# Two-layer token mixer with three gated recurrent branches and feed-forward blocks

A Trainium2 kernel in raw Bass, and a series of changes to it. Each change is traced through the code, then its result is given.

The kernel keeps the activations `X` for 544 tokens in SBUF and runs two layers, each with two feed-forward blocks around a mixer of three recurrent branches. The sync queue streams weight pieces into `raw`, GpSimd splits each into `Wh` and `Wl`, and TensorE forms each dense tile in one of two PSUM slots from three products. The engines follow one list, `ORDER`, in which `weave` places dense tiles and branch tiles between the scan steps; scan products use `SA` and `SB`. ScalarE evaluates the table functions and issues state DMAs, and VectorE does the elementwise work. Semaphore counts such as `tile_done`, `slot_free`, `act_step` and `dve_step` order the engines, and `Chain` orders instructions within one engine.

## The inputs

The reference program's inputs, by name, type and shape:

~~~text
x_prompt: float32 [1, 512, 1024]
x_sample: float32 [8, 4, 1024]
state_hgrn: float32 [2, 8, 4, 128, 128]
state_gla: float32 [2, 8, 4, 64, 128]
state_mlstm_C: float32 [2, 8, 4, 128, 128]
state_mlstm_n: float32 [2, 8, 4, 128]
state_mlstm_m: float32 [2, 8, 4]
ffn1_norm: float32 [2, 1024]
ffn1_w_up: float32 [2, 1024, 5632]
ffn1_w_down: float32 [2, 2816, 1024]
mix_norm: float32 [2, 1024]
w_in: float32 [2, 1024, 8728]
hgrn_lb_raw: float32 [2, 512]
hgrn_out_norm: float32 [2, 128]
gla_w_gate_lr: float32 [2, 16, 256]
gla_b_gate: float32 [2, 256]
gla_out_norm: float32 [2, 128]
mlstm_b_i: float32 [2, 4]
mlstm_b_f: float32 [2, 4]
mlstm_out_norm: float32 [2, 128]
w_branch: float32 [2, 3, 512, 1024]
w_out: float32 [2, 1024, 1024]
ffn2_norm: float32 [2, 1024]
ffn2_w_up: float32 [2, 1024, 5632]
ffn2_w_down: float32 [2, 2816, 1024]
final_norm: float32 [1024]
~~~

## The kernel

This version passes the check below. Parts that the changes do not touch are left out, as marked.

~~~python
import numpy as np
from contextlib import ExitStack
import concourse.bass as bass
from concourse import mybir
F32, F32R, U8 = mybir.dt.float32, mybir.dt.float32r, mybir.dt.uint8
ALU = mybir.AluOpType
ACT = mybir.ActivationFunctionType
P = 128
D_MODEL, D_FF, DEPTH = 1024, 2816, 2
SEQ, DEC_B, DEC_T = 512, 8, 4
SMP = DEC_B * DEC_T
TOK = SEQ + SMP
HALF = TOK // 2
KT = D_MODEL // P
HEADS, CH = 4, 128
NCH = SEQ // CH
LEVELS = 7
S_LEVELS = 2
EPS = 1e-6
FF_BLOCK = 8
FF_TILES = D_FF // P
FF_LAST = FF_TILES - 2 * FF_BLOCK
FFN_TILES = 2 * FF_TILES + 3 * KT
HQ, HF, HI, HG, SMALL, GQ, GK, GV, GG = 0, 4, 8, 12, 16, 17, 19, 21, 25
MIX_TILES = 102
MIX_PIECES = 90
MIX_T0 = MIX_P0 = FFN_TILES
FFN2_T0, FFN2_P0 = MIX_T0 + MIX_TILES, MIX_P0 + MIX_PIECES
TILES, PIECES = FFN2_T0 + FFN_TILES, FFN2_P0 + FFN_TILES
G0, B0, ML, G1, B1, G2, B2, WO = (29, 29), (37, 37), (45, 41), (61, 57), (69, 65), (77, 69), (85, 77), (93, 81)
ONE = 1
RING = 2
RAW = 2
assert TILES % 2 == 0 and PIECES % 2 == 0 and RING == RAW == 2
PG = {"next ffn1": 0, "mix": 8, "ffn2": 16}
P_HN, P_BG, P_BI, P_BF, P_LR = 24, 27, 29, 30, 31
NPAR = P_LR + 256
C_ID, C_DIAG, C_NEG = 0, 128, 256
C_NEGS = C_NEG + 128
C_SEL = C_NEGS + 32
C_BM = C_SEL + 512
NCONST = C_BM + 8
def scan_steps(br):
    if br < 2:
        s = [(("v", br, 0), 2), (("v", br, 1), 2), (("d", br, 0), 2), (("d", br, 1), 4)]
        s += [(("lv", br, l), 7) for l in range(1, LEVELS + 1)]
        s += [(("k", br, 0), 3), (("k", br, 1), 1), (("u", br, 0), 7)]
    else:
        s = [(("v", br, 0), 2), (("v", br, 1), 2)] + [(("a", br, h), 6) for h in range(HEADS)]
        s += [(("k", br, 0), 7), (("k", br, 1), 2), (("u", br, 0), 7), (("un", br, 0), 5), (("ns", br, 0), 1)]
    for h in range(HEADS):
        s += [(("m", br, h), 3)] if br == 2 else []
        s += [(("o", br, h), 8 if br == 2 else 4), (("z", br, h), 8)]
    return s
def weave(tiles, steps, keep=2):
    out, n, spent = [], 0, 0
    parts = []
    for t in tiles:
        parts += [("part", t[1], 0), ("tile", t[1], 1)] if t[0] == "tile" else [t]
    total = sum(w for _, w in steps)
    for s, w in steps:
        out.append(s)
        spent += w
        upto = round(spent * (len(parts) - keep) / total)
        out += parts[n:upto]
        n = upto
    return out + parts[n:]
def mixer_order():
    def group(t0, t1):
        return [("tile", t, 0) for t in range(t0, t1)]
    def branch(b):
        return [("branch", b, m) for m in range(KT)]
    scan0 = scan_steps(0)
    return (group(0, HG) + weave(group(HG, SMALL + 1), scan0[:6], 0)
            + [("rows", 0, 0), ("stab", 0, 0)] + group(GQ, GV) + [("exps", 0, 0), ("cols", 0, 0)]
            + weave(group(GV, G0[0]) + group(G0[0], B0[0]), scan0[6:])
            + weave(branch(0) + group(ML[0], G1[0]), scan_steps(1))
            + weave(group(G1[0], B1[0]) + branch(1) + group(G2[0], B2[0]), scan_steps(2), 4)
            + branch(2) + [("out", 0, 0)])
ORDER = mixer_order()
ONE_SIDED = ("tile", "part", "branch", "out", "stab", "exps")
STEP_NO = {s: i for i, s in enumerate([s for s in ORDER if s[0] not in ONE_SIDED])}
NSTEPS = len(STEP_NO)
def piece_of(t):
    for t0, p0 in (WO, G2, G1, ML):
        if t >= t0:
            return p0 + t - t0
    return t
class Chain:
    def __init__(self, eng, sem):
        self.eng, self.sem, self.base, self.n = eng, sem, ONE, 0
    def did(self, ins):
        ins.then_inc(self.sem, 1)
        self.n += 1
    def sync(self):
        self.eng.wait_ge(self.sem, self.base + self.n)
    def link(self, ins):
        self.did(ins)
        self.sync()
    def loop(self, reg, per):
        outer = Chain(self.eng, self.sem)
        outer.base, outer.n = self.base, self.n
        self.base, self.n = self.base + self.n + reg * per, 0
        return outer
    def end(self, outer, per, times):
        self.sync()
        assert self.n <= per, self.n
        if self.n < per:
            self.eng.sem_inc(self.sem, per - self.n)
        self.base, self.n = outer.base, outer.n + per * times
def build(nc, wst, xT, par_d, lb_d, const_d, lvm_d, fg_d, st_h, st_g, st_c, st_n, st_m,
          yT, p_h, p_g, p_c, p_n, s_h, s_g, s_c, s_n, s_m, x_keep):
    ctx = ExitStack()
    with ctx:
        top = [(nc.sbuf_base + 31) // 32 * 32]
        def sb(name, shape, dt=F32, at=None):
            size = 1 if dt == U8 else 4
            for d in shape[1:]:
                size *= d
            if at is None:
                at = top[0]
                top[0] += (size + 31) // 32 * 32
            return nc.alloc_sbuf_tensor_at(name, shape, dt, offset=at), at
        X, _ = sb("X", [P, KT, TOK])
        Hh, _ = sb("Hh", [P, KT, TOK], F32R)
        Hl, _ = sb("Hl", [P, KT, TOK], F32R)
        raw, _ = sb("raw", [P, RAW, 1024])
        Wh, _ = sb("Wh", [P, RING, 1024], F32R)
        Wl, _ = sb("Wl", [P, RING, 1024], F32R)
        const, _ = sb("const", [P, NCONST])
        ones, _ = sb("ones", [P, P])
        par, _ = sb("par", [P, NPAR])
        parL, _ = sb("parL", [P, DEPTH, 31])
        lvm, _ = sb("lvm", [P, LEVELS * P], U8)
        lbs, _ = sb("lbs", [P, DEPTH, 4])
        lbc, _ = sb("lbc", [P, 8])
        lbt, _ = sb("lbt", [P, 24])
        fg, _ = sb("fg", [P, KT])
        epsc, _ = sb("epsc", [P, 1])
        tmp, tmp_at = sb("tmp", [P, 6, TOK])
        vblk, _ = sb("vblk", [SMP, 1024], at=tmp_at + 3 * TOK * 4)
        dec, _ = sb("dec", [P, HEADS, NCH])
        decs, _ = sb("decs", [P, HEADS, DEC_B])
        wrow, _ = sb("wrow", [P, TOK])
        colG, _ = sb("colG", [P, 16])
        colW, _ = sb("colW", [P, 16])
        colS, _ = sb("colS", [SMP, 8])
        nst, nst_at = sb("nst", [SMP + HEADS, P])
        nS, _ = sb("nS", [P, SMP])
        nP, _ = sb("nP", [P, HEADS, NCH])
        nO, _ = sb("nO", [P, SMP + HEADS])
        nOt, _ = sb("nOt", [SMP + HEADS, P], at=nst_at)
        m0, _ = sb("m0", [HEADS, DEC_B])
        mO, _ = sb("mO", [HEADS, 1 + DEC_B])
# ... lines 155 to 172 left out
        SETS = [setA, setB, setA]
# ... lines 174 to 177 left out
        KB = [kbuf[:, :, :], R1[1][:, 2:4, :], R1[2]]
        KTOK = [R1[0], R1[1][:, 0:2, :], kbuf[:, :, :]]
        OB = [R1[0], kbuf[:, :, :], kbuf[:, :, :]]
        OH = [oh[0], oh[1], oh[0]]
        OL = [olo[0], olo[1], olo[0]]
        dps = [ctx.enter_context(nc.psum_tensor(f"dense{i}", [P, 2, 512], F32)) for i in range(2)]
        SA = ctx.enter_context(nc.psum_tensor("SA", [P, 2, 512], F32))
        SB = ctx.enter_context(nc.psum_tensor("SB", [P, 2, 512], F32))
        def sem(name):
            return ctx.enter_context(nc.semaphore(name))
# ... lines 188 to 206 left out
        pe_step, dve_step, act_step = sem("pe_step"), sem("dve_step"), sem("act_step")
        step_began = sem("step_began")
        split_began = sem("split_began")
        dve_began = sem("dve_began")
        row_x = sem("row_x")
        row_y = sem("row_y")
        row_e = sem("row_e")
        st_upd = sem("st_upd")
        m_in = sem("m_in")
        st_in = [sem("st_in0"), sem("st_in1")]
        st_out = [sem("st_out0"), sem("st_out1")]
        st_mem = sem("st_mem")
        d_exp, e_exp, d_abs = sem("d_exp"), sem("e_exp"), sem("d_abs")
        h_rs, h_of, h_hi, h_lo = sem("h_rs"), sem("h_of"), sem("h_hi"), sem("h_lo")
        br_sig = sem("br_sig")
        mg_f, mg_hi, mg_lo = sem("mg_f"), sem("mg_hi"), sem("mg_lo")
        x_back = sem("x_back")
        y_ready, y_out = sem("y_ready"), sem("y_out")
        out_sem = sem("out_sem")
        ident = const[:, C_ID:C_ID + 128]
        diag = const[:, C_DIAG:C_DIAG + 128]
        def mask(l):
            return lvm[:, (l - 1) * P:l * P]
        def halves(ap):
            return ap.rearrange("p (a b) -> p a b", a=2)
        def f32(ap):
            return ap.bitcast(F32)
        def kt(br, h):
            return h // 2 if br == 1 else h
        def st_no(br, h):
            return h if br == 0 else 4 + h // 2 if br == 1 else 6 + h
        block = ctx.enter_context(nc.Block())
        @block.sync
        def _(sp):
            sp.sem_inc(raw_free, RAW)
            with sp.Fori(0, DEPTH * PIECES // 2) as it:
                for j in range(2):
                    sp.wait_ge(raw_free, it * 2 + (j + 1))
                    sp.dma_start(raw[:, j, :], wst[it * 2 + j, :, :]).then_inc(raw_in[j], 16)
        @block.gpsimd
        def _(pool):
            pool.sem_inc(w_used, RING - 1)
            with pool.Fori(0, DEPTH * PIECES // 2) as it:
                for j in range(2):
                    pool.wait_ge(raw_in[j], it * 16 + 16)
                    pool.wait_ge(w_used, it * 2 + (j + 1))
                    pool.sem_inc(split_began, 1)
                    pool.tensor_scalar(Wh[:, j, :], raw[:, j, :], 1.0, 0.0, ALU.mult, ALU.add).then_inc(glink, 1)
                    pool.wait_ge(glink, it * 4 + (2 * j + 1))
                    pool.tensor_tensor(Wl[:, j, :], raw[:, j, :], f32(Wh[:, j, :]), ALU.subtract).then_inc(glink, 1)
                    pool.wait_ge(glink, it * 4 + (2 * j + 2))
                    pool.sem_inc(w_ready, 1)
                    pool.sem_inc(raw_free, 1)
        @block.tensor
        def _(pe):
            def dense(p, t, ring, slot, use, hi, lo, k0, nk, first=None, part=None):
                if part != 1:
                    pe.wait_ge(w_ready, p + 1)
                    pe.wait_ge(slot_free[slot], ONE + use)
                for k in range(nk) if part is None else range(part * nk // 2, (part + 1) * nk // 2):
                    if first is not None:
                        pe.wait_ge(first[0], first[1] + (k + 1))
                    w0 = (k0 + k) * 128
                    for n, (w, x) in enumerate(((Wh, hi), (Wh, lo), (Wl, hi))):
                        for a in range(2):
                            mm = pe.matmul(dps[slot][:, a, 0:HALF], w[:, ring, w0:w0 + 128],
                                           x[:, k, a * HALF:(a + 1) * HALF],
                                           start=(k == 0 and n == 0), stop=(k == nk - 1 and n == 2))
                    if k == 0 and k0 == 0:
                        pe.wait_ge(tile_done, ONE + t)
                        pe.sem_inc(w_used, 1)
                if part != 0:
                    mm.then_inc(tile_done, 1)
            def rms(n):
                pe.wait_ge(ssq_ready, n + 1)
                for a in range(2):
                    mm = pe.matmul(SB[:, a, 0:HALF], ones[:, :], tmp[:, 3, a * HALF:(a + 1) * HALF],
                                   start=True, stop=True)
                mm.then_inc(rms_sum, 1)
            def ffn(L, t0, p0, norm_no, which):
                hi, lo = ((Hh, Hl), (Mh, Ml))[which]
                def up(off, j, i, first=None):
                    u = L * (TILES // 2) + (t0 + off) // 2 + i * 2 + j // 2
                    dense(L * PIECES + (p0 + off + j) + i * 4, L * TILES + (t0 + off + j) + i * 4,
                          j % RING, j % 2, u, hi, lo, 0, KT, first)
                for b, nf in enumerate((FF_BLOCK, FF_BLOCK, FF_LAST)):
# ... lines 293 to 302 left out
                    with pe.Fori(0, 2) as i:
                        for j in range(4):
                            u = L * (TILES // 2) + (t0 + off + 2 * nf) // 2 + i * 2 + j // 2
                            dense(L * PIECES + (p0 + off + 2 * nf + j) + i * 4,
                                  L * TILES + (t0 + off + 2 * nf + j) + i * 4, j % RING, j % 2, u,
                                  Ah, Al, 0, nf, (ffn_lo, hidden) if j == 0 else None)
            def tile(L, t, hi, lo, nk=KT, p=None, k0=0, first=None, part=None):
                g = MIX_T0 + t
                p = piece_of(t) if p is None else p
                dense(L * PIECES + (MIX_P0 + p), L * TILES + g, (MIX_P0 + p) % RING, g % 2, L * (TILES // 2) + g // 2,
                      hi, lo, k0, nk, first, part)
            def sample_products(br):
                for hh in range(HEADS):
                    mm = pe.matmul(SB[0:SMP, 0, hh * SMP:(hh + 1) * SMP], KB[br][:, kt(br, hh), SEQ:TOK],
                                   R0[br][:, hh, SEQ:TOK], start=True, stop=True)
                return mm
            def tpose(out, in_, idn):
                return pe.transpose(out, in_, idn)
            def step(L, s):
# ... lines 322 to 327 left out
                Q, K, V = R0[br], KB[br], R2[br]
# ... lines 329 to 466 left out
            def sel(q, h):
                return const[32 * q:32 * q + 4, C_SEL + h * 128:C_SEL + (h + 1) * 128]
# ... lines 469 to 490 left out
                pe.sem_inc(tile_done, 1)
                ffn(L, FFN2_T0, FFN2_P0, L * 3 + 2, 1)
            rms(3 * DEPTH)
        @block.scalar
        def _(act):
            ch = Chain(act, alink)
            act.sem_inc(alink, ONE)
            act.sem_inc(act_step, ONE)
            act.sem_inc(slot_free[0], ONE)
            def act_norm(n, L=None):
                act.wait_ge(rms_sum, n + 1)
                ch.sync()
                ch.link(act.activation(halves(tmp[:, 2, :]), SB[:, :, 0:HALF], ACT.Ln, bias=epsc[:, :],
                                       scale=1.0 / D_MODEL))
                act.activation(tmp[:, 2, :], tmp[:, 2, :], ACT.Exp, scale=-0.5).then_inc(rs_ready, 1)
                if L is None:
                    return
                for k in range(KT):
                    act.wait_ge(norm_h, L * KT + (k + 1))
                    act.activation(Hh[:, k, :], tmp[:, k % 2, :], ACT.Copy).then_inc(norm_hi, 1)
            def ffn(L, t0, norm_no, which):
                act_norm(norm_no)
                for b, nf in enumerate((FF_BLOCK, FF_BLOCK, FF_LAST)):
                    off = b * 24
                    with act.Fori(0, nf // 2) as i:
                        for j in range(2):
                            f = L * (2 * FF_TILES) + (which * FF_TILES + b * FF_BLOCK + j) + i * 2
                            use = L * (TILES // 2) + ((t0 + off) // 2 + j + 1) + i * 2
                            act.wait_ge(slot_free[0], ONE + use)
                            act.activation(tmp[:, 4 + j, :], tmp[:, 4 + j, :], ACT.Silu).then_inc(silu_done, 1)
                            act.wait_ge(ffn_prod, f + 1)
                            act.activation(Ah[:, bass.ds(i * 2 + j, 1), :], tmp[:, j:j + 1, :],
                                           ACT.Copy).then_inc(ffn_hi, 1)
                if which:
                    for m in range(KT):
                        use = L * (TILES // 2) + (t0 + off + 2 * nf + m) // 2 + 1
                        scaled_hi(Hh, m, 0, m % 2, use)
            def scaled_hi(dst, m, g0, slot, use):
                act.wait_ge(slot_free[slot], ONE + use)
                act.activation(dst[:, m, :], X[:, m, :], ACT.Copy,
                               scale=par[:, g0 + m:g0 + m + 1]).then_inc(norm_hi, 1)
            def tile_wait(L, t):
                act.wait_ge(tile_done, ONE + L * TILES + (MIX_T0 + t + 1))
            def tile(L, t):
# ... lines 535 to 537 left out
                if t in range(HQ, HF) or t in range(HG, SMALL) or t in range(GG, G0[0]):
                    tile_wait(L, t)
                    act.wait_ge(free, ONE + L * (TILES // 2) + (MIX_T0 + t) // 2)
                    act.activation(halves(tmp[:, t % 2, :]), ps, ACT.Sigmoid).then_inc(sig_done, 1)
                elif t in range(HF, HI):
                    tile_wait(L, t)
                    act.activation(halves(R1[0][:, t - HF, :]), ps, ACT.Sigmoid).then_inc(sig_done, 1)
                    act.activation(halves(kbuf[:, t - HF, :]), ps, ACT.Sigmoid, scale=-1.0).then_inc(free, 1)
                elif t in range(GQ, GK):
                    tile_wait(L, t)
# ... lines 548 to 553 left out
                elif t in range(HI, HG) or t in range(GK, GG) or t in range(ML[0], ML[0] + 12):
# ... lines 555 to 562 left out
                    else:
                        u = t - ML[0]
                        dst = (R0, R1, R2)[u // 4][2][:, u % 4, :]
                        if u // 4 == 1:
                            scale = float(P) ** -0.5
                    act.activation(halves(dst), ps, ACT.Copy, scale=scale).then_inc(free, 1)
                elif t in range(ML[0] + 12, G1[0]):
                    tile_wait(L, t)
                    act.activation(halves(R3[2][:, t - ML[0] - 12, :]), ps, ACT.Sigmoid).then_inc(free, 1)
                elif t >= G0[0]:
                    m = [t - g[0] for g in (G0, G1, G2) if 0 <= t - g[0] < KT][0]
                    tile_wait(L, t)
                    act.activation(halves(gates[:, m, :]), ps, ACT.Sigmoid).then_inc(free, 1)
            def dma_state(L, i, store):
                if i < 4:
                    d, v = (s_h, st_h), (lambda a: a[L, :, i, :, :].rearrange("b d v -> d b v"))
                elif i < 6:
                    d, v = (s_g, st_g), (lambda a: a[L, :, i - 4, :, :].rearrange("b d v -> d b v"))
                else:
                    d, v = (s_c, st_c), (lambda a: a[L, :, i - 6, :, :].rearrange("b d v -> d b v"))
                if store:
                    act.dma_start(v(d[0]), sst[i % 2][:, :, :]).then_inc(st_out[i % 2], 16)
                else:
                    act.dma_start(sst[i % 2][:, :, :], v(d[1])).then_inc(st_in[i % 2], 16)
            def exps(L):
                act.wait_ge(row_x, L + 1)
                ch.did(act.activation(wrow[32:36, :], rows[0:4, 1, :], ACT.Exp))
                ch.did(act.activation(wrow[64:68, :], rows[0:4, 3, :], ACT.Exp, scale=-1.0))
                ch.link(act.activation(rows[0:4, 5, :], rows[0:4, 0, :], ACT.Exp))
                act.sem_inc(row_e, 1)
            def step(L, s):
# ... lines 594 to 598 left out
                if kind == "rows":
# ... lines 600 to 606 left out
                    ch.link(act.activation(setB[:, 6:8, :], setB[:, 4:6, :], ACT.Exp, scale=-1.0))
                    act.activation(setB[:, 6:8, :], setB[:, 6:8, :], ACT.Ln, bias=1.0).then_inc(la_2, 1)
                    act.wait_ge(la_3, L * 1 + 1)
                    ch.did(act.activation(setB[:, 4:6, :], setB[:, 4:6, :], ACT.Exp, scale=1.0 / 16))
                    ch.link(act.activation(rows[0:4, 2, :], rows[0:4, 2, :], ACT.Exp, scale=-1.0))
                    act.activation(rows[0:4, 2, :], rows[0:4, 2, :], ACT.Ln, bias=1.0).then_inc(row_y, 1)
                elif kind == "v":
                    ch.did(act.activation(V[:, 2 * h:2 * h + 2, 0:SEQ], SA[:, :, :], ACT.Copy))
                    ch.did(act.activation(vts[:, 2 * h:2 * h + 2, :].rearrange("p a b -> p (a b)"),
                                          SB[0:SMP, 0, 0:2 * P], ACT.Copy))
                elif kind == "a":
                    act.wait_ge(d_exp, (L * HEADS + h) + 1)
                    act.activation(att[:, h, 0:SEQ], att[:, h, 0:SEQ], ACT.Exp).then_inc(e_exp, 1)
                    act.activation(att[0:SMP, h, SEQ:TOK], att[0:SMP, h, SEQ:TOK], ACT.Exp).then_inc(e_exp, 1)
                elif kind == "k":
                    nt = 2 if br == 1 else 4
                    if h == 0:
                        for i in range(nt):
# ... lines 625 to 630 left out
                            elif i % 2 == 0:
                                ch.did(act.activation(Tk[:, i:i + 2, 0:SEQ], src[:, :, :], ACT.Copy))
                    elif br == 2:
                        for i in range(nt):
                            ch.did(act.activation(kts[:, i, :], SA[0:SMP, 0, i * P:(i + 1) * P], ACT.Copy,
                                                  scale=colS[:, 4 + i:5 + i]))
                    else:
                        ch.did(act.activation(kts[:, 0:nt, :].rearrange("p a b -> p (a b)"),
                                              SA[0:SMP, 0, 0:nt * P], ACT.Copy))
                elif kind == "ns":
                    ch.link(act.activation(nOt[:, :], SA[0:SMP + HEADS, 0, 0:P], ACT.Copy))
                    act.dma_start(s_n[L, :, :], nOt[0:SMP, :]).then_inc(out_sem, 16)
                    act.dma_start(p_n[L, :, :], nOt[SMP:SMP + HEADS, :]).then_inc(out_sem, 16)
                elif kind == "m":
                    ch.did(act.activation(tmp[:, 3, 0:SEQ], SA[:, 0, :], ACT.Copy))
                    ch.did(act.activation(tmp[:, 3, SEQ:TOK], SA[:, 1, 0:SMP], ACT.Copy))
                elif kind == "o":
                    if h == 0:
                        act.wait_ge(dve_step, ONE + L * NSTEPS + (STEP_NO[("u", br, 0)] + 1))
                        for i in range(2 if br == 1 else 4):
                            dst = (p_h, p_g, p_c)[br]
                            act.dma_start(dst[L, i, :, :], K[:, i, 3 * CH:4 * CH]).then_inc(out_sem, 16)
                    if br == 2:
                        act.activation(tmp[:, 5, 0:SEQ], SB[:, 0, :], ACT.Abs).then_inc(d_abs, 1)
                        act.activation(tmp[:, 5, SEQ:TOK], SB[:, 1, 0:SMP], ACT.Abs).then_inc(d_abs, 1)
                    if br < 2:
                        ch.did(act.activation(O[:, h, 0:SEQ], SA[:, 0, :], ACT.Copy))
                        ch.did(act.activation(O[:, h, SEQ:TOK], SA[:, 1, 0:SMP], ACT.Copy))
                        ch.did(act.activation(tmp[:, 2, 0:SEQ], SA[:, 0, :], ACT.Square))
                        ch.did(act.activation(tmp[:, 2, SEQ:TOK], SA[:, 1, 0:SMP], ACT.Square))
                    n = st_no(br, h)
                    if 0 < n < 9 and (br != 1 or h % 2 == 0):
                        act.wait_ge(st_out[(n - 1) % 2], L * 80 + 16 * ((n - 1) // 2 + 1))
                        dma_state(L, n + 1, False)
                elif kind == "z":
                    idx = L * 12 + (br * 4 + h)
                    ch.link(act.activation(halves(tmp[:, 5, :]), SA[:, :, 0:HALF], ACT.Ln, bias=epsc[:, :],
                                           scale=1.0 / P))
                    act.activation(tmp[:, 5, :], tmp[:, 5, :], ACT.Exp, scale=-0.5).then_inc(h_rs, 1)
                    act.wait_ge(h_of, idx + 1)
                    act.activation(OH[br][:, h, :], O[:, h, :], ACT.Copy).then_inc(h_hi, 1)
                    if br != 1 or h % 2 == 1:
                        act.wait_ge(st_upd, idx + 1)
                        dma_state(L, st_no(br, h), True)
                ch.sync()
                act.sem_inc(act_step, 1)
            act.dma_start(parL[:, :, :], par_d).then_inc(par_in, 16)
            for i in range(4):
                act.dma_start(X[:, 2 * i:2 * i + 2, :], xT[:, 2 * i:2 * i + 2, :]).then_inc(x_in[i], 16)
            act.dma_start(const[:, :], const_d).then_inc(consts_in, 16)
            act.dma_start(kbuf[:, 0:2, 0:448], lvm_d).then_inc(consts_in, 16)
            act.dma_start(lbt[:, 0:8], lb_d).then_inc(consts_in, 16)
            act.dma_start(fg[:, :], fg_d).then_inc(consts_in, 16)
            act.wait_ge(par_in, 16)
            for m in range(KT):
                act.wait_ge(x_in[m // 2], 16)
                act.activation(Hh[:, m, :], X[:, m, :], ACT.Copy,
                               scale=parL[:, DEPTH - 1, m:m + 1]).then_inc(norm_hi, 1)
            act.wait_ge(const_ready, 1)
            act.activation(lbt[:, 8:16], lbt[:, 8:16], ACT.Exp).then_inc(const_ready, 1)
            with act.Fori(0, DEPTH) as L:
# ... lines 692 to 698 left out
                for s in ORDER:
# ... lines 700 to 705 left out
                    elif s[0] == "out":
                        act.dma_start(s_m[L, :, :], mO[:, :]).then_inc(out_sem, 16)
                        for m in range(KT):
                            act.wait_ge(mg_f, (L * KT + m) + 1)
                            act.activation(Hh[:, m, :], X[:, m, :], ACT.Copy).then_inc(mg_hi, 1)
                        act.wait_ge(mg_lo, (L + 1) * KT)
                        act.wait_ge(x_read, L * 32 + 16)
# ... lines 713 to 731 left out
        def _(dve):
# ... lines 733 to 736 left out
            TT, TS, STT = dve.tensor_tensor, dve.tensor_scalar, dve.scalar_tensor_tensor
            def square_sum(m):
                ch.sync()
                ch.link(TT(tmp[:, 4:5, :], X[:, m, :], X[:, m, :], ALU.mult))
                ch.did(TT(tmp[:, 3:4, :], tmp[:, 3:4, :], tmp[:, 4:5, :], ALU.add))
            def ssq_start():
                ch.did(dve.memset(tmp[:, 3, :], 0.0))
            def ssq_end():
                ch.sync()
                dve.sem_inc(ssq_ready, 1)
            def scaled_lo(dst, hi, m, g, n):
                dve.wait_ge(norm_hi, n * KT + (m + 1))
                STT(dst[:, m, :], X[:, m, :], g, f32(hi[:, m, :]), ALU.mult, ALU.subtract).then_inc(norm_lo, 1)
            def norm(n, g0):
                dve.wait_ge(rs_ready, n + 1)
                for k in range(KT + 1):
                    if k < KT:
                        if k > 1:
                            dve.wait_ge(norm_lo, n * KT + (k - 1))
                        STT(tmp[:, k % 2, :], X[:, k, :], par[:, g0 + k:g0 + k + 1], tmp[:, 2, :],
                            ALU.mult, ALU.mult).then_inc(norm_h, 1)
                    if k:
                        dve.wait_ge(norm_hi, n * KT + k)
                        TT(Hl[:, k - 1, :], tmp[:, (k - 1) % 2, :], f32(Hh[:, k - 1, :]),
                           ALU.subtract).then_inc(norm_lo, 1)
            def ffn(L, t0, norm_no, which):
# ... lines 763 to 765 left out
                for b, nf in enumerate((FF_BLOCK, FF_BLOCK, FF_LAST)):
                    off = b * 24
                    with dve.Fori(0, nf // 2) as i:
                        for j in range(2):
                            use = L * (TILES // 2) + ((t0 + off) // 2 + j + 1) + i * 2
                            f = L * (2 * FF_TILES) + (which * FF_TILES + b * FF_BLOCK + j) + i * 2
                            dve.wait_ge(tile_done, ONE + L * TILES + (t0 + off + 2 * j + 1) + i * 4)
                            TT(halves(tmp[:, 4 + j, :]), dps[0][:, :, 0:HALF], rs, ALU.mult).then_inc(slot_free[0], 1)
                            dve.wait_ge(tile_done, ONE + L * TILES + (t0 + off + 2 * j + 2) + i * 4)
                            TT(halves(tmp[:, j, :]), dps[1][:, :, 0:HALF], rs, ALU.mult).then_inc(slot_free[1], 1)
                            dve.wait_ge(slot_free[1], ONE + use)
                            dve.wait_ge(silu_done, f + 1)
                            TT(tmp[:, j, :], tmp[:, j, :], tmp[:, 4 + j, :], ALU.mult).then_inc(ffn_prod, 1)
# ... lines 779 to 781 left out
                    if b < 2:
                        with dve.Fori(0, 2) as i:
                            for j in range(4):
                                dve.wait_ge(tile_done, ONE + L * TILES + (t0 + off + 2 * nf + j + 1) + i * 4)
                                xs = X[:, bass.ds(i * 4 + j, 1), :].rearrange("p a (b c) -> p (a b) c", b=2)
                                STT(xs, dps[j % 2][:, :, 0:HALF], 0.5, xs, ALU.mult,
                                    ALU.add).then_inc(slot_free[j % 2], 1)
                ssq_start()
                for m in range(KT):
                    t = t0 + off + 2 * nf + m
                    dve.wait_ge(tile_done, ONE + L * TILES + (t + 1))
                    STT(halves(X[:, m, :]), dps[m % 2][:, :, 0:HALF], 0.5, halves(X[:, m, :]), ALU.mult,
                        ALU.add).then_inc(slot_free[m % 2], 1)
                    dve.wait_ge(slot_free[m % 2], ONE + L * (TILES // 2) + (t // 2 + 1))
                    square_sum(slice(m, m + 1))
# ... lines 797 to 800 left out
            def tile(L, t):
# ... lines 802 to 806 left out
                if t in silu_no:
# ... lines 808 to 815 left out
                    dst = (R0[0][:, t, :] if t < HF else R3[0][:, t - HG, :] if t < SMALL
                           else R3[1][:, t - GG, :])
                    TT(halves(dst), ps, halves(tmp[:, t % 2, :]), ALU.mult).then_inc(free, 1)
                elif t == SMALL:
                    dve.wait_ge(tile_done, ONE + L * TILES + (g + 1))
# ... lines 821 to 825 left out
                    dve.sem_inc(lr_used, 2)
            def tree(ap, op, width, levels, first=1):
                for l in range(first, levels + 1):
                    bs, hf = 1 << l, 1 << (l - 1)
                    v = ap[:, 0:width].rearrange("p (n b) -> p n b", b=bs)
                    ch.link(TT(v[:, :, hf:bs], v[:, :, hf:bs],
                               v[:, :, hf - 1:hf].to_broadcast([HEADS, width // bs, hf]), op))
# ... lines 833 to 885 left out
            def qkt_update(br, l):
                w = TOK if l <= S_LEVELS else SEQ
                bs, hf = 1 << l, 1 << (l - 1)
                def bl(ap):
                    return ap[:, :, 0:w].rearrange("p h (n b) -> p h n b", b=bs)
                T = R1[br] if br == 0 else R1[1][:, 0:2, :]
# ... lines 892 to 904 left out
            def step(L, s):
# ... lines 906 to 934 left out
                elif kind == "lv":
# ... lines 936 to 956 left out
                    if h == LEVELS:
                        T = R1[br][:, 0:nt, :]
                        ch.did(dve.tensor_copy(dec[:, 0:nt, :], T[:, :, 0:SEQ:CH]))
                        ch.did(dve.tensor_copy(decs[:, 0:nt, :], T[:, :, SEQ:TOK:DEC_T]))
                elif kind == "a":
# ... lines 962 to 972 left out
                    ch.did(dve.tensor_copy(decs[:, h, :], SB[:, 0, 64 + DEC_T - 1:96:DEC_T]))
                    dve.wait_ge(e_exp, (L * HEADS + h) * 2 + 2)
                    ch.did(TT(att[:, h, 0:SEQ], att[:, h, 0:SEQ], SA[:, 1, :], ALU.mult))
                    ch.did(TT(att[0:SMP, h, SEQ:TOK], att[0:SMP, h, SEQ:TOK], SB[0:SMP, 0, 32:64], ALU.mult))
# ... lines 977 to 985 left out
                elif kind == "un":
                    U = SA[:, 0, 0:16].rearrange("p (h c) -> p h c", c=4)
# ... lines 988 to 991 left out
                    v = nO[:, 0:SMP].rearrange("p (b h) -> p b h", h=4)
                    ch.link(TT(v, nS[:, :].rearrange("p (b h) -> p b h", h=4),
                               decs[:, :, :].rearrange("p h b -> p b h"), ALU.mult))
                    ch.link(TT(v, v, SA[:, 0, 64:96].rearrange("p (h b) -> p b h", b=8), ALU.add))
                    ch.did(dve.tensor_copy(nO[:, SMP:SMP + HEADS], nP[:, :, NCH - 1]))
                elif kind == "m":
                    for c in range(1, NCH):
                        cs = slice(c * CH, (c + 1) * CH)
                        ch.did(TS(tmp[:, 5, cs], Q[:, h, cs], nP[:, h, c - 1:c], None, ALU.mult))
                    ch.did(TT(tmp[:, 5, SEQ:TOK].rearrange("p (b t) -> p b t", t=DEC_T),
                              Q[:, h, SEQ:TOK].rearrange("p (b t) -> p b t", t=DEC_T),
                              nS[:, h:SMP:4].unsqueeze(2).to_broadcast([P, DEC_B, DEC_T]), ALU.mult))
                elif kind == "o":
                    if br == 2:
                        nb = tmp[:, 3, :]
                        dve.wait_ge(d_abs, (L * HEADS + h) * 2 + 2)
                        ch.link(TT(nb, nb, tmp[:, 5, :], ALU.max))
                        ch.link(dve.reciprocal(nb, nb))
                        ch.did(TT(O[:, h, 0:SEQ], SA[:, 0, :], nb[:, 0:SEQ], ALU.mult))
                        ch.did(TT(O[:, h, SEQ:TOK], SA[:, 1, 0:SMP], nb[:, SEQ:TOK], ALU.mult))
                        ch.sync()
                        ch.did(TT(tmp[:, 2, :], O[:, h, :], O[:, h, :], ALU.mult))
                    ch.did(TT(vblk[:, :].rearrange("p (b v) -> p b v", v=P),
                              vts[:, h, :].unsqueeze(1).to_broadcast([SMP, DEC_B, P]),
                              const[0:SMP, C_BM:C_BM + 8].unsqueeze(2).to_broadcast([SMP, DEC_B, P]), ALU.mult))
                elif kind == "z":
                    sl = slice(64 * (h % 2), 64 * (h % 2) + 64) if br == 1 else slice(0, P)
                    n = 64 if br == 1 else P
                    st = sst[st_no(br, h) % 2]
                    ch.link(TT(st[sl], st[sl],
                               decs[sl, kt(br, h), :].unsqueeze(2).to_broadcast([n, DEC_B, P]), ALU.mult))
                    TT(st[sl].rearrange("p (a b) v -> p a (b v)", a=2),
                       st[sl].rearrange("p (a b) v -> p a (b v)", a=2), SB[sl, :, :], ALU.add).then_inc(st_upd, 1)
                    idx = L * 12 + (br * 4 + h)
                    dve.wait_ge(h_rs, idx + 1)
                    ch.link(STT(O[:, h, :], O[:, h, :], par[:, P_HN + br:P_HN + br + 1], tmp[:, 5, :],
                                ALU.mult, ALU.mult))
                    TT(O[:, h, :], O[:, h, :], R3[br][:, h, :], ALU.mult).then_inc(h_of, 1)
# ... lines 1030 to 1034 left out
            def branch(L, br, m):
# ... lines 1036 to 1043 left out
                TT(halves(dst[:, m, :]), dps[slot][:, :, 0:HALF], halves(gates[:, m, :]),
                   ALU.mult).then_inc(slot_free[slot], 1)
                if br:
                    dve.wait_ge(slot_free[slot], ONE + L * (TILES // 2) + (g // 2 + 1))
                    ins = TT(X[:, m, :], X[:, m, :], gates[:, m, :], ALU.add)
                    if br == 1:
                        ch.did(ins)
                    else:
                        ins.then_inc(mg_f, 1)
                        if m:
                            merged_lo(L, m - 1)
                        if m == KT - 1:
                            merged_lo(L, m)
            def merged_lo(L, m):
                dve.wait_ge(mg_hi, (L * KT + m) + 1)
                TT(Hl[:, m, :], X[:, m, :], f32(Hh[:, m, :]), ALU.subtract).then_inc(mg_lo, 1)
            ch.did(dve.memset(ones[:, :], 1.0))
            ch.did(dve.memset(epsc[:, :], EPS))
            ch.did(dve.memset(wrow[:, :], 0.0))
            dve.wait_ge(par_in, 16)
            ssq_start()
            for m in range(KT):
                dve.wait_ge(x_in[m // 2], 16)
                square_sum(slice(m, m + 1))
                if m == KT - 1:
                    ssq_end()
                scaled_lo(Hl, Hh, m, parL[:, DEPTH - 1, m:m + 1], 0)
            dve.wait_ge(consts_in, 64)
            a, b = lbt[:, 0:4], lbt[:, 4:8]
            ch.did(dve.tensor_copy(lvm[:, :].rearrange("p (a b) -> p a b", a=2), kbuf[:, 0:2, 0:448]))
            ch.link(TT(lbt[:, 16:20], a, b, ALU.max))
            ch.did(TT(lbt[:, 8:12], a, lbt[:, 16:20], ALU.subtract))
            ch.did(TT(lbt[:, 12:16], b, lbt[:, 16:20], ALU.subtract))
# ... lines 1077 to 1088 left out
            with dve.Fori(0, DEPTH) as L:
# ... lines 1090 to 1109 left out
                for m in range(KT):
                    g = MIX_T0 + WO[0] + m
                    dve.wait_ge(tile_done, ONE + L * TILES + (g + 1))
                    TT(halves(X[:, m, :]), dps[g % 2][:, :, 0:HALF], halves(X[:, m, :]),
                       ALU.add).then_inc(slot_free[g % 2], 1)
                    dve.wait_ge(slot_free[g % 2], ONE + L * (TILES // 2) + (g // 2 + 1))
                    square_sum(slice(m, m + 1))
# ... lines 1117 to 1125 left out
            for k in range(KT):
                STT(X[:, k, :], X[:, k, :], fg[:, k:k + 1], tmp[:, 2, :], ALU.mult, ALU.mult).then_inc(y_ready, 1)
def _tiles(w):
    return w.reshape(w.shape[0] // P, P, w.shape[1] // P, P).transpose(0, 2, 1, 3)
# ... lines 1130 to 1133 left out
        def put(tiles, at=0):
            nonlocal n
            out[l, n, :, at:at + tiles.shape[0], :] = tiles.transpose(1, 0, 2)
        def ffn(up, down):
            nonlocal n
            up, down = _tiles(up), _tiles(down)
            for f0, nf in ((0, FF_BLOCK), (FF_BLOCK, FF_BLOCK), (2 * FF_BLOCK, FF_LAST)):
                for f in range(f0, f0 + nf):
                    put(up[:, f]); n += 1
                    put(up[:, FF_TILES + f]); n += 1
                for m in range(KT):
                    put(down[f0:f0 + nf, m]); n += 1
# ... lines 1146 to 1152 left out
        def proj(x):
            nonlocal n
            for i in range(x.shape[1] // P):
                put(_tiles(x)[:, i]); n += 1
        def gate(b):
            proj(part[15][:, b * D_MODEL:(b + 1) * D_MODEL])
        def branch(b):
            nonlocal n
            t = _tiles(a["w_branch"][l, b])
            for m in range(0, KT, 2):
                put(t[:, m]); put(t[:, m + 1], 4); n += 1
# ... lines 1164 to 1194 left out
def kernel(**inputs):
# ... lines 1196 to 1198 left out
    def cols(v, n):
        return v.reshape(DEPTH, n, P).transpose(2, 0, 1)
# ... lines 1201 to 1227 left out
    args = [nc.dram_tensor(k, v.shape, mybir.dt.from_np(v.dtype), kind="ExternalInput").ap() for k, v in arrays.items()]
# ... lines 1229 to 1234 left out
    args += [nc.dram_tensor(k, s, F32, kind="ExternalOutput").ap() for k, s in outs.items()]
    args.append(nc.dram_tensor("x_keep", (P, KT, TOK), F32, kind="Internal").ap())
# ... lines 1237 to 1246 left out
~~~

## The check

Each version is built for the chip and then run in the instruction-level simulator with its race detector on. The run must end, and the outputs must be finite and agree with the reference within bounds. A version can fail by a data race (a PSUM bank conflict among them), a semaphore race, a deadlock, NaN or inf, wrong values, a read of memory that it has not written, or a refusal by the build. The simulator fills memory that was never written with NaN and refuses most reads of bytes that still belong to an earlier tile.

## Change 1, to the kernel above

~~~diff
--- before.py
+++ after.py
@@ -17,6 +17,9 @@
 LEVELS = 7
 S_LEVELS = 2
 EPS = 1e-6
+ROOT_EPS = 1e-3
+TINY = 1e-36
+HUGE = 1e37
 FF_BLOCK = 8
 FF_TILES = D_FF // P
 FF_LAST = FF_TILES - 2 * FF_BLOCK
@@ -136,7 +139,7 @@
         lbc, _ = sb("lbc", [P, 8])
         lbt, _ = sb("lbt", [P, 24])
         fg, _ = sb("fg", [P, KT])
-        epsc, _ = sb("epsc", [P, 1])
+        epsc, _ = sb("epsc", [P, 2])
         tmp, tmp_at = sb("tmp", [P, 6, TOK])
         vblk, _ = sb("vblk", [SMP, 1024], at=tmp_at + 3 * TOK * 4)
         dec, _ = sb("dec", [P, HEADS, NCH])
@@ -216,7 +219,8 @@
         st_in = [sem("st_in0"), sem("st_in1")]
         st_out = [sem("st_out0"), sem("st_out1")]
         st_mem = sem("st_mem")
-        d_exp, e_exp, d_abs = sem("d_exp"), sem("e_exp"), sem("d_abs")
+        d_exp, e_exp = sem("d_exp"), sem("e_exp")
+        den_sq, num_sq = sem("den_sq"), sem("num_sq")
         h_rs, h_of, h_hi, h_lo = sem("h_rs"), sem("h_of"), sem("h_hi"), sem("h_lo")
         br_sig = sem("br_sig")
         mg_f, mg_hi, mg_lo = sem("mg_f"), sem("mg_hi"), sem("mg_lo")
@@ -500,7 +504,7 @@
             def act_norm(n, L=None):
                 act.wait_ge(rms_sum, n + 1)
                 ch.sync()
-                ch.link(act.activation(halves(tmp[:, 2, :]), SB[:, :, 0:HALF], ACT.Ln, bias=epsc[:, :],
+                ch.link(act.activation(halves(tmp[:, 2, :]), SB[:, :, 0:HALF], ACT.Ln, bias=epsc[:, 0:1],
                                        scale=1.0 / D_MODEL))
                 act.activation(tmp[:, 2, :], tmp[:, 2, :], ACT.Exp, scale=-0.5).then_inc(rs_ready, 1)
                 if L is None:
@@ -642,8 +646,8 @@
                     act.dma_start(s_n[L, :, :], nOt[0:SMP, :]).then_inc(out_sem, 16)
                     act.dma_start(p_n[L, :, :], nOt[SMP:SMP + HEADS, :]).then_inc(out_sem, 16)
                 elif kind == "m":
-                    ch.did(act.activation(tmp[:, 3, 0:SEQ], SA[:, 0, :], ACT.Copy))
-                    ch.did(act.activation(tmp[:, 3, SEQ:TOK], SA[:, 1, 0:SMP], ACT.Copy))
+                    ch.did(act.activation(tmp[:, 3, 0:SEQ], SA[:, 0, :], ACT.Square, scale=ROOT_EPS))
+                    ch.did(act.activation(tmp[:, 3, SEQ:TOK], SA[:, 1, 0:SMP], ACT.Square, scale=ROOT_EPS))
                 elif kind == "o":
                     if h == 0:
                         act.wait_ge(dve_step, ONE + L * NSTEPS + (STEP_NO[("u", br, 0)] + 1))
@@ -651,11 +655,14 @@
                             dst = (p_h, p_g, p_c)[br]
                             act.dma_start(dst[L, i, :, :], K[:, i, 3 * CH:4 * CH]).then_inc(out_sem, 16)
                     if br == 2:
-                        act.activation(tmp[:, 5, 0:SEQ], SB[:, 0, :], ACT.Abs).then_inc(d_abs, 1)
-                        act.activation(tmp[:, 5, SEQ:TOK], SB[:, 1, 0:SMP], ACT.Abs).then_inc(d_abs, 1)
+                        act.activation(tmp[:, 5, 0:SEQ], SB[:, 0, :], ACT.Square, scale=ROOT_EPS).then_inc(den_sq, 1)
+                        act.activation(tmp[:, 5, SEQ:TOK], SB[:, 1, 0:SMP], ACT.Square,
+                                       scale=ROOT_EPS).then_inc(den_sq, 1)
+                        act.activation(tmp[:, 2, 0:SEQ], SA[:, 0, :], ACT.Square).then_inc(num_sq, 1)
+                        act.activation(tmp[:, 2, SEQ:TOK], SA[:, 1, 0:SMP], ACT.Square).then_inc(num_sq, 1)
+                    ch.did(act.activation(O[:, h, 0:SEQ], SA[:, 0, :], ACT.Copy))
+                    ch.did(act.activation(O[:, h, SEQ:TOK], SA[:, 1, 0:SMP], ACT.Copy))
                     if br < 2:
-                        ch.did(act.activation(O[:, h, 0:SEQ], SA[:, 0, :], ACT.Copy))
-                        ch.did(act.activation(O[:, h, SEQ:TOK], SA[:, 1, 0:SMP], ACT.Copy))
                         ch.did(act.activation(tmp[:, 2, 0:SEQ], SA[:, 0, :], ACT.Square))
                         ch.did(act.activation(tmp[:, 2, SEQ:TOK], SA[:, 1, 0:SMP], ACT.Square))
                     n = st_no(br, h)
@@ -664,7 +671,8 @@
                         dma_state(L, n + 1, False)
                 elif kind == "z":
                     idx = L * 12 + (br * 4 + h)
-                    ch.link(act.activation(halves(tmp[:, 5, :]), SA[:, :, 0:HALF], ACT.Ln, bias=epsc[:, :],
+                    ch.link(act.activation(halves(tmp[:, 5, :]), SA[:, :, 0:HALF], ACT.Ln,
+                                           bias=epsc[:, 1:2] if br == 2 else epsc[:, 0:1],
                                            scale=1.0 / P))
                     act.activation(tmp[:, 5, :], tmp[:, 5, :], ACT.Exp, scale=-0.5).then_inc(h_rs, 1)
                     act.wait_ge(h_of, idx + 1)
@@ -1004,13 +1012,10 @@
                 elif kind == "o":
                     if br == 2:
                         nb = tmp[:, 3, :]
-                        dve.wait_ge(d_abs, (L * HEADS + h) * 2 + 2)
+                        dve.wait_ge(den_sq, (L * HEADS + h) * 2 + 2)
                         ch.link(TT(nb, nb, tmp[:, 5, :], ALU.max))
-                        ch.link(dve.reciprocal(nb, nb))
-                        ch.did(TT(O[:, h, 0:SEQ], SA[:, 0, :], nb[:, 0:SEQ], ALU.mult))
-                        ch.did(TT(O[:, h, SEQ:TOK], SA[:, 1, 0:SMP], nb[:, SEQ:TOK], ALU.mult))
-                        ch.sync()
-                        ch.did(TT(tmp[:, 2, :], O[:, h, :], O[:, h, :], ALU.mult))
+                        dve.wait_ge(num_sq, (L * HEADS + h) * 2 + 2)
+                        ch.link(STT(tmp[:, 2, :], nb, HUGE, tmp[:, 2, :], ALU.min, ALU.add))
                     ch.did(TT(vblk[:, :].rearrange("p (b v) -> p b v", v=P),
                               vts[:, h, :].unsqueeze(1).to_broadcast([SMP, DEC_B, P]),
                               const[0:SMP, C_BM:C_BM + 8].unsqueeze(2).to_broadcast([SMP, DEC_B, P]), ALU.mult))
@@ -1058,7 +1063,8 @@
                 dve.wait_ge(mg_hi, (L * KT + m) + 1)
                 TT(Hl[:, m, :], X[:, m, :], f32(Hh[:, m, :]), ALU.subtract).then_inc(mg_lo, 1)
             ch.did(dve.memset(ones[:, :], 1.0))
-            ch.did(dve.memset(epsc[:, :], EPS))
+            ch.did(dve.memset(epsc[:, 0:1], EPS))
+            ch.did(dve.memset(epsc[:, 1:2], TINY))
             ch.did(dve.memset(wrow[:, :], 0.0))
             dve.wait_ge(par_in, 16)
             ssq_start()
~~~

The change replaces branch 2's absolute value, reciprocal and multiply with scaled squares that enter the final root-mean-square as its epsilon term, leaving `O` unnormalized. Two things are to be checked: whether the sum in `tmp[:, 2, :]`, with `HUGE` and `TINY`, stays finite and gives the same normalized output, and whether ScalarE's new writes to `tmp[:, 2, :]` and `O` come after every earlier access to them.

Step "m" leaves `(1e-3·SA)²` in `tmp[:, 3, :]`, and step "o" leaves `(1e-3·den)²` in `tmp[:, 5, :]`. Their maximum is `1e-6·D²`, where D is the value that was inverted before. The `STT` adds it, capped at 1e37, to num², so both terms are nonnegative and nothing cancels. The column mean gives `mean(num²) + 1e-6·D²`. Dividing num by its root equals dividing num/D by the root of `mean((num/D)²) + 1e-6`, and `EPS` is 1e-6. `TINY`, a normal fp32 number, keeps `Ln` off zero. The column sum stays finite for D up to 1e21 and |num| up to 1e18; the cap alone does not ensure this, since 128 terms of 1e37 make 1.28e39, past the fp32 limit of 3.4e38.

ScalarE leaves the preceding "z" through `act.wait_ge(h_of, idx + 1)`. VectorE raises `h_of` with its last product there, after reading `h_rs`, which follows the `Ln` of the summed squares; old uses of `tmp[:, 2, :]` are over. At head 0 the wait on `dve_step` past "u" stands before the `O` copies into `kbuf`. VectorE adds only after `num_sq` reaches `(L * HEADS + h) * 2 + 2`, two increments per head. `ch.sync()` closes the copies before "z" raises `h_rs`. `ch.link` finishes reading `nb` before `vblk` reuses its bytes.

Verdict: it passes the check.

Result: the version passed the check.

## Change 2, on top of change 1

~~~diff
--- before.py
+++ after.py
@@ -19,7 +19,6 @@
 EPS = 1e-6
 ROOT_EPS = 1e-3
 TINY = 1e-36
-HUGE = 1e37
 FF_BLOCK = 8
 FF_TILES = D_FF // P
 FF_LAST = FF_TILES - 2 * FF_BLOCK
@@ -53,7 +52,7 @@
         s += [(("k", br, 0), 7), (("k", br, 1), 2), (("u", br, 0), 7), (("un", br, 0), 5), (("ns", br, 0), 1)]
     for h in range(HEADS):
         s += [(("m", br, h), 3)] if br == 2 else []
-        s += [(("o", br, h), 8 if br == 2 else 4), (("z", br, h), 8)]
+        s += [(("o", br, h), 5 if br == 2 else 4), (("z", br, h), 8)]
     return s
 def weave(tiles, steps, keep=2):
     out, n, spent = [], 0, 0
@@ -1010,15 +1009,15 @@
                               Q[:, h, SEQ:TOK].rearrange("p (b t) -> p b t", t=DEC_T),
                               nS[:, h:SMP:4].unsqueeze(2).to_broadcast([P, DEC_B, DEC_T]), ALU.mult))
                 elif kind == "o":
+                    ch.did(TT(vblk[:, :].rearrange("p (b v) -> p b v", v=P),
+                              vts[:, h, :].unsqueeze(1).to_broadcast([SMP, DEC_B, P]),
+                              const[0:SMP, C_BM:C_BM + 8].unsqueeze(2).to_broadcast([SMP, DEC_B, P]), ALU.mult))
                     if br == 2:
                         nb = tmp[:, 3, :]
                         dve.wait_ge(den_sq, (L * HEADS + h) * 2 + 2)
                         ch.link(TT(nb, nb, tmp[:, 5, :], ALU.max))
                         dve.wait_ge(num_sq, (L * HEADS + h) * 2 + 2)
-                        ch.link(STT(tmp[:, 2, :], nb, HUGE, tmp[:, 2, :], ALU.min, ALU.add))
-                    ch.did(TT(vblk[:, :].rearrange("p (b v) -> p b v", v=P),
-                              vts[:, h, :].unsqueeze(1).to_broadcast([SMP, DEC_B, P]),
-                              const[0:SMP, C_BM:C_BM + 8].unsqueeze(2).to_broadcast([SMP, DEC_B, P]), ALU.mult))
+                        ch.did(TT(tmp[:, 2, :], tmp[:, 2, :], nb, ALU.add))
                 elif kind == "z":
                     sl = slice(64 * (h % 2), 64 * (h % 2) + 64) if br == 1 else slice(0, P)
                     n = 64 if br == 1 else P
~~~

The change removes the `HUGE` clamp, moves the `vblk` product ahead of branch 2's denominator work, ends that work with `ch.did`, and lowers the branch 2 "o" weight to 5. Two things are to be checked: whether the bytes of `vblk` are disjoint from those of `tmp` still to be read as `nb`, and whether the unclamped sum in `tmp[:, 2, :]` stays finite.

One row of `tmp` is 544 × 4 = 2176 bytes, so row 3 lies at bytes 6528 to 8704 of `tmp`. `vblk` is placed with `at=tmp_at + 3 * TOK * 4`, which is byte 6528, and holds 1024 × 4 = 4096 bytes on partitions 0 to 31. It covers all of row 3 and most of row 4 there. In branch 2, step "m" puts the scaled floor into row 3. Step "o" now writes the `vblk` product over it first, and then `ch.link(TT(nb, nb, tmp[:, 5, :], ALU.max))` reads row 3 through `tmp`. At head 0 of branch 2, partitions 0 to 31 of that read belong to `vblk`, so the simulator refuses it. A chip would take masked `vts` for the floor.

The same `TT` also writes its maximum over the first 2176 bytes of `vblk`, spoiling the product for its later use; the refused read precedes that write. The unclamped sum adds two nonnegative squares and is not what breaks. Branches 0 and 1 skip the `if br == 2` block, so they do not meet the fault.

Verdict: it reads memory that it has not written, or goes out of bounds.

Result: the version read memory that it had not written, or went out of bounds.

~~~text
RuntimeError: Attempt to read data for sbuf tensor tmp_65 (id: 22) accessed memory that's potentially conflicting with
  - vblk_66 (line 125, 
~~~

## Change 3, on top of change 1

~~~diff
--- before.py
+++ after.py
@@ -19,7 +19,6 @@
 EPS = 1e-6
 ROOT_EPS = 1e-3
 TINY = 1e-36
-HUGE = 1e37
 FF_BLOCK = 8
 FF_TILES = D_FF // P
 FF_LAST = FF_TILES - 2 * FF_BLOCK
@@ -53,7 +52,7 @@
         s += [(("k", br, 0), 7), (("k", br, 1), 2), (("u", br, 0), 7), (("un", br, 0), 5), (("ns", br, 0), 1)]
     for h in range(HEADS):
         s += [(("m", br, h), 3)] if br == 2 else []
-        s += [(("o", br, h), 8 if br == 2 else 4), (("z", br, h), 8)]
+        s += [(("o", br, h), 5 if br == 2 else 4), (("z", br, h), 8)]
     return s
 def weave(tiles, steps, keep=2):
     out, n, spent = [], 0, 0
@@ -1015,7 +1014,7 @@
                         dve.wait_ge(den_sq, (L * HEADS + h) * 2 + 2)
                         ch.link(TT(nb, nb, tmp[:, 5, :], ALU.max))
                         dve.wait_ge(num_sq, (L * HEADS + h) * 2 + 2)
-                        ch.link(STT(tmp[:, 2, :], nb, HUGE, tmp[:, 2, :], ALU.min, ALU.add))
+                        ch.link(TT(tmp[:, 2, :], tmp[:, 2, :], nb, ALU.add))
                     ch.did(TT(vblk[:, :].rearrange("p (b v) -> p b v", v=P),
                               vts[:, h, :].unsqueeze(1).to_broadcast([SMP, DEC_B, P]),
                               const[0:SMP, C_BM:C_BM + 8].unsqueeze(2).to_broadcast([SMP, DEC_B, P]), ALU.mult))
~~~

The change replaces the clamped `STT` into `tmp[:, 2, :]` with a plain add, deletes `HUGE`, and lowers the branch 2 "o" weight in `scan_steps` from 8 to 5. Two things are to be checked: whether the `ORDER` that `weave` now produces satisfies every wait and buffer reuse on all engines, and whether `nb` and its sum stay finite without the clamp.

The fourth `weave` receives 8 tiles from `G1`, 8 entries of `branch(1)` and 8 tiles from `G2`: 16 + 8 + 16 = 40 entries, of which `keep=4` remain for the end. The scan weights now total 50 + 4 × 16 = 114, and the other 36 entries are spread over them. Both lists keep their own order, and `STEP_NO` counts no tile, part or branch, so every step number is unchanged. Scan 2 reads the `ML` tiles, and `branch(1)` reads `OH[1]`; both come from the preceding `weave`. `OH[2]` is `oh[0]`, whose reader `branch(0)` is there too. The woven tiles write `gates`, `X` and `dps`, while the steps use `SA`, `SB` and `tmp`. This interleaving keeps both lists in order and satisfies the waits.

`nb` is `1e-6·D²`. The clamp altered it only above 1e37, and 128 such terms make 1.28e39, past the fp32 limit of 3.4e38. It therefore altered no column whose sum was finite, and the plain add of two nonnegative terms gives the same value. `ch.link` still completes the read of `nb` before `vblk` is written.

Verdict: it passes the check.

Result: the version passed the check.

## Change 4, on top of change 1

~~~diff
--- before.py
+++ after.py
@@ -53,7 +53,7 @@
         s += [(("k", br, 0), 7), (("k", br, 1), 2), (("u", br, 0), 7), (("un", br, 0), 5), (("ns", br, 0), 1)]
     for h in range(HEADS):
         s += [(("m", br, h), 3)] if br == 2 else []
-        s += [(("o", br, h), 8 if br == 2 else 4), (("z", br, h), 8)]
+        s += [(("o", br, h), 5 if br == 2 else 4), (("z", br, h), 8)]
     return s
 def weave(tiles, steps, keep=2):
     out, n, spent = [], 0, 0
@@ -646,8 +646,8 @@
                     act.dma_start(s_n[L, :, :], nOt[0:SMP, :]).then_inc(out_sem, 16)
                     act.dma_start(p_n[L, :, :], nOt[SMP:SMP + HEADS, :]).then_inc(out_sem, 16)
                 elif kind == "m":
-                    ch.did(act.activation(tmp[:, 3, 0:SEQ], SA[:, 0, :], ACT.Square, scale=ROOT_EPS))
-                    ch.did(act.activation(tmp[:, 3, SEQ:TOK], SA[:, 1, 0:SMP], ACT.Square, scale=ROOT_EPS))
+                    ch.did(act.activation(tmp[:, 3, 0:SEQ], SA[:, 0, :], ACT.Copy))
+                    ch.did(act.activation(tmp[:, 3, SEQ:TOK], SA[:, 1, 0:SMP], ACT.Copy))
                 elif kind == "o":
                     if h == 0:
                         act.wait_ge(dve_step, ONE + L * NSTEPS + (STEP_NO[("u", br, 0)] + 1))
~~~

The change lowers the branch 2 "o" weight in `scan_steps` to 5 and makes step "m" copy `SA` into `tmp[:, 3, :]` instead of writing its scaled square. Two things are to be checked: whether the `ORDER` from `weave` keeps every wait satisfiable, and whether `tmp[:, 3, :]` and `tmp[:, 5, :]` hold quantities of the same scale and power when `ALU.max` compares them.

With "o" at 5, the branch 2 weights total 50 + 4 × 16 = 114, and `weave` spreads 36 of its 40 tile and branch entries over them. The order inside each list stays fixed, and `STEP_NO` skips tiles, parts and branches. Scan 2's inputs come from the `ML` tiles of the preceding `weave`, so every wait still names an earlier entry or its own.

Step "m" now copies `SA` unchanged into `tmp[:, 3, :]`; call that floor f. Step "o" still writes `tmp[:, 5, :]` with `ACT.Square, scale=ROOT_EPS`, which is `1e-6·den²`. `ALU.max` thus compares f with `1e-6·den²`, a first power without scale against a scaled square.

The normalization needs `1e-6·max(f², den²)`. For f = 1 and |den| ≤ 1 it gets 1 where it needs 1e-6, a factor of a million. Where f is the true denominator, num is f·h, so the effective epsilon beside `mean(h²)` becomes 1/f instead of 1e-6, which for f near 1 is as large as a `mean(h²)` of order one. `Ln` and `Exp` turn this into a too small factor on `O`, which reaches `X` through `branch(2)` and then layer 1's states: wrong values.

Verdict: it gives wrong values.

Result: the version gave wrong values.

~~~text
output 0 (1, 512, 1024): relative error 8.767e-02 (under 2e-2 is asked for); farthest at (0, 0, 18): 14.021940231323242 for -7.0153489112854
output 1 (8, 4, 1024): relative error 1.279e-01 (under 2e-2 is asked for); farthest at (7, 0, 732): -3.8852319717407227 for 7.822957992553711
output 2 (2, 1, 4, 128, 128): relative error 2.408e-02 (under 2e-2 is asked for); farthest at (1, 0, 1, 113, 114): 0.334039568901062 for 0.4182463586330414
output 3 (2, 1, 4, 64, 128): relative error 4.039e-02 (under 2e-2 is asked for); farthest at (1, 0, 1, 32, 73): 14.277433395385742 for 13.165189743041992
output 4 (2, 1, 4, 128, 128): relative error 4.747e-02 (under 2e-2 is asked for); farthest at (1, 0, 3, 65, 89): 0.4184519648551941 for 0.3335694968700409
[cut]
~~~

## Change 5, on top of change 3

~~~diff
--- before.py
+++ after.py
@@ -52,7 +52,7 @@
         s += [(("k", br, 0), 7), (("k", br, 1), 2), (("u", br, 0), 7), (("un", br, 0), 5), (("ns", br, 0), 1)]
     for h in range(HEADS):
         s += [(("m", br, h), 3)] if br == 2 else []
-        s += [(("o", br, h), 5 if br == 2 else 4), (("z", br, h), 8)]
+        s += [(("o", br, h), 8 if br == 2 else 4), (("z", br, h), 8)]
     return s
 def weave(tiles, steps, keep=2):
     out, n, spent = [], 0, 0
~~~

The change sets the branch 2 "o" weight in `scan_steps` back from 5 to 8, keeping the unclamped add into `tmp[:, 2, :]`. Two things are to be checked: whether the `ORDER` that `weave` builds from this weight respects the waits on `tile_done`, `slot_free` and the step semaphores, and whether the sum of `tmp[:, 2, :]` and `nb` stays finite without `HUGE`.

Weight 8 makes the branch 2 steps total 50 + 4 × (3 + 8 + 8) = 126. After "ns" the spent weight is 50, so `round(50 * 36 / 126)` = 14 of the 40 entries are out: both halves of tiles 61 to 67. Tile 68 follows among the heads, still ahead of `branch(1)`, because `out += parts[n:upto]` keeps the list order. When a step stands between the halves of a tile, the partial sum waits in `dps`, which no scan step writes, and `dense` with `part=1` skips its opening waits. A `slot_free` wait in `dense` refers to an earlier tile, consumed earlier in `ORDER`. `STEP_NO` leaves out tiles, parts and branches, so `act_step` and `dve_step` targets hold.

`tmp[:, 2, :]` holds num² and `nb` holds `1e-6·D²`, both nonnegative, so their sum cannot produce inf − inf. Overflow of one element of `nb` needs D above 1.8e22, and of its sum over 128 partitions D above 1.6e21; the cap never applied to num². Below that the removed cap of 1e37 was idle, so each finite sum is unchanged. The add ends in `ch.link`, which completes its read of `nb` before the `vblk` product overwrites those bytes.

Verdict: it passes the check.

Result: the version passed the check.

## Change 6, on top of change 3

~~~diff
--- before.py
+++ after.py
@@ -1014,10 +1014,7 @@
                         dve.wait_ge(den_sq, (L * HEADS + h) * 2 + 2)
                         ch.link(TT(nb, nb, tmp[:, 5, :], ALU.max))
                         dve.wait_ge(num_sq, (L * HEADS + h) * 2 + 2)
-                        ch.link(TT(tmp[:, 2, :], tmp[:, 2, :], nb, ALU.add))
-                    ch.did(TT(vblk[:, :].rearrange("p (b v) -> p b v", v=P),
-                              vts[:, h, :].unsqueeze(1).to_broadcast([SMP, DEC_B, P]),
-                              const[0:SMP, C_BM:C_BM + 8].unsqueeze(2).to_broadcast([SMP, DEC_B, P]), ALU.mult))
+                        ch.did(TT(tmp[:, 2, :], tmp[:, 2, :], nb, ALU.add))
                 elif kind == "z":
                     sl = slice(64 * (h % 2), 64 * (h % 2) + 64) if br == 1 else slice(0, P)
                     n = 64 if br == 1 else P
~~~

The change deletes the `vblk` product from VectorE's step "o" for all branches and turns the `ch.link` on the branch 2 add into `ch.did`. Two things are to be checked: whether the add into `tmp[:, 2, :]` has completed before another engine is told to read it, and whether any remaining reader of `vblk` finds the current head's masked `vts` there.

The branch 2 add into `tmp[:, 2, :]` is now the last instruction of VectorE's "o". It is counted by `ch.did`, as the removed `vblk` product was in that position, so it is published as that product was. No later instruction of the step needs an immediate wait on it.

`vblk` holds 1024 fp32 on 32 partitions: for each of 8 samples, the current head's `vts` masked by `C_BM`. In "z", VectorE adds `SB[sl, :, :]`, 2 × 512 = 1024 columns, to the 8 × 128 sample state. The masked values match these per-sample columns and no printed line uses them otherwise, so the product into `SB`, which is among the lines left out, must read `vblk` for every head. Its writer is gone for all three branches.

The bytes of `vblk`, 6528 to 10624 from the start of `tmp`, are all of row 3 and most of row 4 of `tmp` on partitions 0 to 31. `square_sum` writes both rows through `tmp` before the mixer starts. Branch 0, head 0 therefore reads through `vblk` bytes that belong to `tmp`, and the simulator refuses the read, before branch 2's add is reached. A chip would mix leftover row contents into the sample states.

Verdict: it reads memory that it has not written, or goes out of bounds.

Result: the version read memory that it had not written, or went out of bounds.

~~~text
RuntimeError: Attempt to read data for sbuf tensor vblk_66 (id: 23) accessed memory that's potentially conflicting with
  - tmp_65 (line 125, 
~~~
